# A change to a kernel

A Trainium2 kernel in raw Bass. Each change is traced through the code before it is run; then its result is given, and at the end why.

## The inputs

From the reference program:

~~~python
D_MODEL = 1024
BATCH = 1
SEQ = 256
DEPTH = 2
CHUNK = 64
Q_BLOCK = 128
MEM_LEN = 256
A_HEADS = 8
A_HEAD_DIM = 64
A_LEFT_CHUNKS = 8
A_BAND = (A_LEFT_CHUNKS + 1) * CHUNK
A_REL_MIN = -(CHUNK - 1)
A_REL_MAX = 256
A_REL_SIZE = A_REL_MAX - A_REL_MIN + 1
B_HEADS = 8
B_Q_LORA = 384
B_KV_LORA = 256
B_NOPE = 64
B_ROPE = 32
B_V = 64
ROPE_BASE = 10000.0
C_HEADS = 8
C_HEAD_DIM = 64
N_BRANCHES = 3
BRANCH_WIDTH = 512
A_COLS = 3 * A_HEADS * A_HEAD_DIM
B_COLS = B_Q_LORA + B_KV_LORA + B_ROPE
C_COLS = 3 * C_HEADS * C_HEAD_DIM
GATE_COLS = N_BRANCHES * D_MODEL
IN_COLS = A_COLS + B_COLS + C_COLS + C_HEADS + GATE_COLS
XA_HEADS = 4
XA_HEAD_DIM = 128
FFN_HIDDEN = ((8 * D_MODEL // 3 + 255) // 256) * 256
LN_EPS = 1e-5
RMS_EPS = 1e-6
CTX_LEN = 256
GRID_W = 64
A_WIDTH = 512
A_GROUPS = 4
CHUNK_2 = 128
B_QK_DIM = 64
B_V_DIM = 2 * B_QK_DIM
B_WIDTH = B_HEADS * B_V_DIM
QK_COLS = 2 * B_HEADS * B_QK_DIM
ROPE_THETA = 10000.0
C_WIDTH = 512
CONV_W = 3
N_BRANCH = 3
A_U = 0
def setup_inputs(seed=0):
    out = dict(first_inputs(seed))
    for name, value in second_inputs(seed + 1).items():
        if name != "x":
            out[name + "_2"] = value
    return out
def setup_inputs(seed=0):
    import zlib
    import numpy as np
    out = dict(_drawn_inputs(seed))
    spreads = {}
    factors = {'b_gate': 8.0,
     'b_q_norm': 8.0,
     'b_kv_norm': 8.0,
     'norm1_g_2': 4.497,
     'norm2_g_2': 18.791,
     'sgu_ln_g_2': 49.944,
     'sgu_b_2': 49.648,
     'q_norm_g_2': 29.551,
     'k_norm_g_2': 34.774,
     'lam_q1_2': 3.299,
     'lam_k1_2': 200.0,
     'lam_q2_2': 6.346,
     'lam_k2_2': 200.0,
     'subln_g_2': 200.0,
     'ffn_conv_b_2': 20.447}
    for name, (base, spread) in spreads.items():
        noise = np.random.default_rng([zlib.crc32(name.encode()), seed]).standard_normal(out[name].shape)
        drawn = base * np.exp(spread * noise) if base else spread * noise
        out[name] = __import__('jax').numpy.asarray(drawn.astype(out[name].dtype))
    for name, factor in factors.items():
        out[name] = (out[name] * factor).astype(out[name].dtype)
    return out
~~~

## The kernel

This version passes the check below. Parts that the changes do not touch are left out, as marked.

~~~python
from collections import Counter
from contextlib import ExitStack, contextmanager
import concourse.bass as bass
from concourse import mybir
F32, F32R, I32, BF16 = mybir.dt.float32, mybir.dt.float32r, mybir.dt.int32, mybir.dt.bfloat16
ALU, ACT, AX = mybir.AluOpType, mybir.ActivationFunctionType, mybir.AxisListType
P, D, T, L = 128, 1024, 256, 2
KD = D // P
CH = 512
SLOTS, UNIT = 4, 1024
FFN = 2816
NCH = FFN // 256
# ... lines 13 to 17 left out
QL, KVL, NH = 384, 256, 8
# ... lines 19 to 23 left out
C1 = dict(ident=0, ones=128, flip=256, mask=384, perm=896, invf=1024, sign=1025)
# ... lines 25 to 28 left out
class Count:
# ... lines 30 to 38 left out
    def next(self, sem, n=1, view=""):
        self.seen[(sem.name, view)] += n
        return self.value((sem.name, view))
    def ahead(self, sem, n=1, view=""):
        value = self.next(sem, n, view)
        self.seen[(sem.name, view)] -= n
        return value
    def skip(self, sem, n=1, view=""):
        self.seen[(sem.name, view)] += n
    @contextmanager
    def loop(self, count):
        me = (self.name, self.n)
        self.n += 1
        before = Counter(self.seen)
        with self.eng.Fori(0, count) as i:
            self.loops.append((i, self.strides.get(me, {})))
            yield i
            self.loops.pop()
        per = {k: v - before[k] for k, v in self.seen.items() if v != before[k]}
        self.found[me] = per
        for k, v in per.items():
            self.seen[k] = before[k] + v * count
def at(start, n):
    return slice(start, start + n) if isinstance(start, int) else bass.ds(start, n)
def build(nc, a, strides):
    found = {}
    with ExitStack() as ctx:
        def sb(name, words, dt=F32, parts=P):
            return ctx.enter_context(nc.sbuf_tensor(name, [parts, words], dt))
        x = sb("x", KD * T)
        in_hi, in_lo = sb("in_hi", KD * T, F32R), sb("in_lo", KD * T, F32R)
        Z = sb("Z", 72 * T)
        br_hi, br_lo = sb("br_hi", 16 * T, F32R), sb("br_lo", 16 * T, F32R)
# ... lines 72 to 75 left out
        probs = sb("probs", 4 * CH)
        ytok = sb("ytok", 2 * T)
        c1, c2 = sb("c1", NC1), sb("c2", NC2 + 4)
        cosE, sinE = sb("cosE", T), sb("sinE", T)
# ... lines 80 to 84 left out
        small = sb("small", 256)
# ... lines 86 to 90 left out
        lin = ctx.enter_context(nc.psum_tensor("lin", [P, 2, 2 * CH], F32))
        aux = ctx.enter_context(nc.psum_tensor("aux", [P, 4, CH], F32))
        def sem(name):
            return ctx.enter_context(nc.semaphore(name))
# ... lines 95 to 97 left out
        units_used = sem("units_used")
        x_ready = sem("x_ready")
        x_hi = sem("x_hi")
        inputs_ready = sem("inputs_ready")
# ... lines 102 to 109 left out
        proj_ready = sem("proj_ready")
        rope_in = sem("rope_in")
        rope_swap = sem("rope_swap")
        rope_done = sem("rope_done")
# ... lines 114 to 116 left out
        logf_ready = sem("logf_ready")
        f_bc = sem("f_bc")
        ftok_read = sem("ftok_read")
# ... lines 120 to 129 left out
        y_lo_done = sem("y_lo_done")
# ... lines 131 to 146 left out
        qk_ss = sem("qk_ss")
        qk_std = sem("qk_std")
        qk_norm = sem("qk_norm")
# ... lines 150 to 155 stand in the diff
        kv_landed = sem("kv_landed")
        lam_sum = sem("lam_sum")
        lam_exp = sem("lam_exp")
# ... lines 159 to 179 left out
        lin_free = [ctx.enter_context(nc.semaphore(f"lin_free{i}")) for i in range(2)]
        def zt(i, n=1):
            return Z[:, i * T:(i + n) * T]
        def zdyn(i, n=1, lo=0, hi=P):
            return Z[lo:hi, at(i * T, n * T)]
        def three(ap, n):
            return ap.rearrange("p (n t) -> p n t", n=n)
        def over(ap, n, parts=P):
            return ap.unsqueeze(1).to_broadcast([parts, n, T])
# ... lines 189 to 198 left out
        def chunk_units(unit, view, k, kn, kper, c, width=CH):
# ... lines 200 to 245 left out
        def second_units(unit, loop, l):
            k = l * KD
            for j in range(2):
                chunk_units(unit, w_in2, k, KD, 2, j * CH)
# ... lines 250 to 258 stand in the diff
            ffn_units(unit, loop, gu2, kview(a["ffn_down_2"]), l)
        def context_kv_units(unit, l):
# ... lines 261 to 273 left out
        def _(sp):
# ... lines 275 to 279 left out
            sp.dma_start(bforget[:, :], a["b_forget"].unsqueeze(0).to_broadcast([P, L * NH])).then_inc(bf_landed, 16)
# ... lines 281 to 307 left out
        def _(pool):
            t = Count(pool, "pool", strides, found)
            pool.sem_inc(lo_ready, SLOTS)
            n = [0]
            def lo_part(src):
# ... lines 313 to 315 left out
                pool.tensor_tensor(wlo[slot][:, :], raw[slot][:, :], whi[slot][:, :].bitcast(F32),
                                   ALU.subtract).then_inc(lo_ready, 1)
            def pass_slots(l):
                t.skip(raw_free, ADA_UNITS - SLOTS)
                for _ in range(SLOTS):
                    pool.wait_ge(raw_free, t.next(raw_free))
                    pool.sem_inc(lo_ready, 1)
# ... lines 323 to 325 left out
        def _(pe):
            t = Count(pe, "pe", strides, found)
            n = [0]
            ident, ones = c1[:, 0:128], c1[:, 128:256]
# ... lines 330 to 341 left out
            def feature_chunk(p, kn, kper, base=0, src=None, width=CH, tiles=((0, P), (P, P), (2 * P, P), (3 * P, P)), fresh=False):
                xh, xl = src or (in_hi, in_lo)
                pe.wait_ge(lin_free[p], t.next(lin_free[p]))
                for k0 in range(0, kn, kper):
                    if fresh and k0 in (0, KD // 2):
                        pe.wait_ge(inputs_ready, t.next(inputs_ready))
                    wh, wl = next_unit()
                    for k in range(k0, k0 + kper):
                        for j, (c, w) in enumerate(tiles):
                            c += (k - k0) * width
                            mm = product(lin[0:w, p, j * T:(j + 1) * T], wh[:, c:c + w], wl[:, c:c + w],
                                         tile(xh, base + k), tile(xl, base + k), k == 0 and j % 2 == 0, k == kn - 1)
                    mm.then_inc(units_used, 1)
# ... lines 355 to 358 left out
            def token_chunk(p, src=None):
                xh, xl = src or (in_hi, in_lo)
                pe.wait_ge(lin_free[p], t.next(lin_free[p]))
# ... lines 362 to 370 left out
            def wide(kn, src, fresh=False):
                xh, xl = src
                pe.wait_ge(lin_free[0], t.next(lin_free[0]))
                pe.wait_ge(lin_free[1], t.next(lin_free[1]))
                for k in range(kn):
                    if fresh and k in (0, KD // 2):
                        pe.wait_ge(inputs_ready, t.next(inputs_ready))
# ... lines 378 to 382 left out
            def feature_mean(out, src, ready, done):
                for k in range(KD):
                    if k % 4 == 0:
                        pe.wait_ge(ready, t.next(ready))
                    mm = pe.matmul(out, ones, src[:, k * T:(k + 1) * T], start=(k == 0), stop=(k == KD - 1))
                mm.then_inc(done, 1)
            def ffn():
                pe.wait_ge(inputs_ready, t.ahead(inputs_ready))
# ... lines 391 to 403 left out
                with t.loop(NCH // 2):
                    feature_chunk(1, KD, 2)
                    down(0)
                    feature_chunk(0, KD, 2)
                    down(1)
                pe.wait_ge(hid_lo, t.next(hid_lo))
                for k in range(2):
                    for half in range(2):
                        wh, wl = next_unit()
                        for c in range(4):
                            j = half * 4 + c
# ... lines 415 to 427 stand in the diff
                for u in units:
                    slot = n[0] % SLOTS
# ... lines 430 to 436 left out
            def modulation_trans():
                pe.wait_ge(lin_free[1], t.next(lin_free[1]))
                pe.wait_ge(mod_row, t.next(mod_row))
                for j in range(4):
                    mm = pe.matmul(lin[:, 1, 2 * j:2 * j + 2], ytok[0:2, j * P:(j + 1) * P], ident[0:2, 0:2],
                                   start=True, stop=True)
                mm.then_inc(mod_trans, 1)
            def head_fours(rows, rel=False):
                with t.loop(2) as i:
                    def scores(h):
# ... lines 447 to 454 stand in the diff
                            if rows == 64:
                                r, q = 64 * (h % 2), h // 2 * T + tt * P
                                mm = pe.matmul(out, k_st[r:r + 64, q:q + P], k_st[r:r + 64, (2 + h // 2) * T:(3 + h // 2) * T],
                                               start=True, stop=not rel)
                            else:
                                mm = pe.matmul(out, k_st[0:rows, h * T + tt * P:h * T + (tt + 1) * P],
                                               Z[0:rows, at(i * (4 * T) + (26 + h) * T, T)], start=True, stop=True)
                            if rel:
                                mm = pe.matmul(out, c1[:, C1["flip"]:C1["flip"] + P],
# ... lines 464 to 491 left out
            def head_pairs(pairs, rows, vbase, dv):
                with t.loop(pairs) as pair:
                    pe.wait_ge(y_lo_done, t.next(y_lo_done))
# ... lines 495 to 529 left out
            def first_layer():
# ... lines 531 to 541 left out
                feature_chunk(0, KD, 2)
                token_chunk(1)
                pe.wait_ge(lin_free[0], t.next(lin_free[0]))
                for k0 in range(0, KD, 4):
                    wh, wl = next_unit()
                    for k in range(k0, k0 + 4):
                        w = slice((k - k0) * NH, (k - k0 + 1) * NH)
                        for tt in range(2):
                            s = slice(k * T + tt * P, k * T + (tt + 1) * P)
# ... lines 551 to 556 stand in the diff
                    pe.wait_ge(lin_free[p], t.next(lin_free[p]))
                    for u in range(2):
                        wh, wl = next_unit()
                        for k in range(3):
                            for j in range(2):
                                c, o = k * 192 + j * 96, (2 * u + j) * T
# ... lines 563 to 568 stand in the diff
                    for u in range(2):
                        wh, wl = next_unit()
                        for k in range(2):
                            for j in range(2):
                                c, o = k * 256 + j * P, (2 * u + j) * T
                                product(lin[:, 1, o:o + T], wh[:, c:c + P], wl[:, c:c + P],
                                        tile(br_hi, 11 + k), tile(br_lo, 11 + k), k == 0 and j == 0, k == 1)
                            vh, vl = (three(w[:, k * 256:(k + 1) * 256], 2)[:, :, 64:128] for w in (wh, wl))
                            for tt in range(2):
                                s = slice((11 + k) * T + tt * P, (11 + k) * T + (tt + 1) * P)
# ... lines 579 to 614 stand in the diff
                feature_mean(aux[:, 3, 0:T], x, resid_ready, mean_ready)
                token_chunk(0, (br_hi, br_lo))
                feature_mean(aux[:, 2, 0:T], zt(32, 8), sq_ready, var_ready)
                feature_chunk(1, KD, 2, fresh=True)
                head_pairs(2, P, 28, P)
                pe.wait_ge(y_lo_done, t.ahead(y_lo_done))
                wide(4, (br_hi, br_lo))
# ... lines 622 to 639 left out
            def diff_heads(kts):
                def scores(n):
# ... lines 642 to 644 left out
                    pe.wait_ge(lin_free[tt], t.next(lin_free[tt]))
# ... lines 646 to 669 left out
            def second_layer(kts, rotate):
# ... lines 671 to 681 left out
                feature_chunk(1, KD, 2)
                qk_squares()
                for c in range(3):
                    feature_chunk(c % 2, KD, 2)
                    qk_partners(c, rotate)
                    qk_squares()
                feature_chunk(1, KD, 2)
                qk_partners(3, rotate)
                feature_chunk(0, KD, 2)
# ... lines 691 to 705 stand in the diff
                ffn()
            pe.sem_inc(raw_free, SLOTS)
            pe.sem_inc(units_used, SLOTS)
            t.skip(lo_ready, SLOTS)
# ... lines 710 to 729 left out
        def _(act):
            t = Count(act, "act", strides, found)
            n = [0]
            def hi_parts(count):
                for _ in range(count):
# ... lines 735 to 738 left out
                    act.activation(whi[slot][:, :], raw[slot][:, :], ACT.Copy).then_inc(hi_ready, 1)
# ... lines 740 to 745 left out
            def evacuate(p, units, dst, src=None, func=ACT.Copy):
                chunk_done(units)
                act.activation(dst, lin[:, p, :] if src is None else src, func).then_inc(lin_free[p], 1)
            def input_hi(dst, src):
                act.wait_ge(x_ready, t.next(x_ready))
                act.activation(dst, src, ACT.Copy).then_inc(x_hi, 1)
            def root(dst, src, done, scale, e):
                act.activation(dst, src, ACT.Sqrt, bias=eps[0:dst.shape[0], e:e + 1], scale=scale).then_inc(done, 1)
# ... lines 754 to 765 left out
            def head_fours():
                def exps(h):
# ... lines 768 to 772 left out
                    act.drain().then_inc(exp_done, 1)
                with t.loop(2):
                    exps(0)
                    for h in range(4):
# ... lines 777 to 779 left out
                        act.activation(probs[:, 2 * CH:3 * CH], aux[:, 2, :], ACT.Copy).then_inc(pt_ready, 1)
            def head_pairs(pairs):
                with t.loop(pairs):
                    for s in range(2):
                        act.wait_ge(maxed, t.next(maxed))
                        for tt in range(2):
                            c, o = 2 * s + tt, slice(s * CH + tt * T, s * CH + (tt + 1) * T)
                            act.activation(probs[:, o], aux[:, s, tt * T:(tt + 1) * T], ACT.Exp,
                                           bias=small[:, 132 + c:133 + c], accum_out=small[:, 136 + c:137 + c])
                        act.drain().then_inc(exp_done, 1)
# ... lines 790 to 807 stand in the diff
            def ffn(conv):
                def hidden(p, units):
# ... lines 810 to 818 left out
                    act.activation(br_hi[:, p * CH:(p + 1) * CH], zt(12 + 2 * p, 2), ACT.Copy).then_inc(hid_hi, 1)
# ... lines 820 to 824 left out
            def first_layer(l):
                for tt in range(2):
                    src = a["rel"][at(l * NH, NH), :]
                    win = bass.AP(src.tensor, src.offset + (129 - tt * P), [[1, P], [2 * T, NH], [1, T]])
                    act.dma_start(zt(50 + tt * NH, NH).rearrange("p (h t) -> p h t", h=NH), win).then_inc(bias_landed, 16)
# ... lines 830 to 834 left out
                act.drain()
# ... lines 836 to 843 left out
                evacuate(0, 2, small[:, 0:16], lin[:, 0, 0:16])
                act.drain().then_inc(f_raw, 1)
                act.wait_ge(f_abs, t.next(f_abs))
                act.activation(small[:, 64:80], small[:, 48:64], ACT.Exp, scale=-1.0)
                act.drain()
                act.activation(small[:, 80:96], small[:, 64:80], ACT.Ln, bias=eps[:, 2:3]).then_inc(f_log, 1)
# ... lines 850 to 855 stand in the diff
                                   ACT.Copy).then_inc(lin_free[1], 1)
                    act.activation(three2(zt(34, 4))[:, :, half * T:(half + 1) * T], three2(lin[:, 0, :])[:, :, 0:T],
                                   ACT.Copy).then_inc(lin_free[0], 1)
                act.drain().then_inc(proj_ready, 1)
                for _ in range(3):
                    head_fours()
                for sl in range(SLOTS):
# ... lines 863 to 869 stand in the diff
                consumed(8)
                evacuate(1, 4, zt(4, 4))
# ... lines 872 to 875 left out
                act.drain().then_inc(proj_ready, 1)
# ... lines 877 to 894 left out
            def qk_square(c):
                act.drain()
                act.activation(probs[:, 0:2 * CH], zt(8 + 4 * c, 4), ACT.Square).then_inc(qk_sq, 1)
# ... lines 898 to 900 left out
            def store_kv(l):
                act.drain().then_inc(v_stored, 1)
# ... lines 903 to 905 left out
            def diff_heads(kts):
                def exps(n):
                    p = n % 2
                    act.wait_ge(maxed, t.next(maxed))
                    for m in range(2):
                        i = act.activation(probs[:, (2 * p + m) * CH:(2 * p + m) * CH + kts * P],
                                           lin[:, p, m * CH:m * CH + kts * P], ACT.Exp,
                                           bias=stat(n, "minus")[:, m:m + 1], accum_out=stat(n, "total")[:, m:m + 1])
                    i.then_inc(lin_free[p], 1)
                    act.drain().then_inc(exp_done, 1)
                with t.loop(2):
                    exps(0)
                    for n in range(8):
# ... lines 919 to 921 left out
                        act.activation(probs_t[:, 0:kts * P], aux[:, 0, 0:kts * P], ACT.Copy).then_inc(pt_ready, 1)
            def second_layer(l, kts, rotate):
                act.dma_start(zt(60, 2), a["sgu_w"][at(l * P, P), :]).then_inc(sgu_landed, 16)
                act.dma_start(zt(62, 2), a["sgu_b"][at(l, 1), :].to_broadcast([P, CH])).then_inc(sgu_landed, 16)
                act.dma_start(zt(64), a["lam"][at(l, 1), :].to_broadcast([P, T])).then_inc(sgu_landed, 16)
# ... lines 927 to 930 left out
                act.activation(small[:, 18:20], small[:, 16:18], ACT.Exp).then_inc(lam_exp, 1)
                evacuate(0, 4, zt(0, 4), func=ACT.Gelu_apprx_tanh)
                evacuate(1, 4, zt(4, 4), func=ACT.Gelu_apprx_tanh)
                act.drain().then_inc(gelu_ready, 1)
# ... lines 935 to 952 left out
                act.drain().then_inc(proj_ready, 1)
                evacuate(1, 4, zt(24, 4))
                input_hi(br_hi[:, 12 * T:16 * T], zt(66, 4))
                evacuate(0, 4, zt(28, 4))
                if not rotate:
                    store_kv(0)
                diff_heads(kts)
                if not rotate:
# ... lines 961 to 970 stand in the diff
                ffn(True)
                consumed(4)
                act.wait_ge(resid2, t.next(resid2, 2))
            for p in range(2):
                act.sem_inc(lin_free[p], 1)
            act.wait_ge(c_landed, t.next(c_landed, 16))
            act.activation(silc[:, :], silc[:, :], ACT.Silu).then_inc(silu_c, 1)
            t.skip(units_used, SLOTS, "done")
            act.dma_start(zt(66, 4), a["const_z"]).then_inc(zconst_landed, 16)
            act.dma_start(ytok[0:96, 0:T].bitcast(I32), a["positions"].to_broadcast([96, T])).then_inc(pos_landed, 16)
# ... lines 981 to 983 left out
            for table in (sinE, cosE):
                act.wait_ge(rope_ang, t.next(rope_ang))
                act.activation(table[0:96, :], probs[0:96, 0:T], ACT.Sin).then_inc(rope_sin, 1)
# ... lines 987 to 1010 left out
        def _(dve):
            t = Count(dve, "dve", strides, found)
            settle = dve.drain
            def copy(dst, src):
                return dve.tensor_scalar(dst, src, 1.0, None, ALU.mult)
            def tt_(dst, a0, b0, op):
                return dve.tensor_tensor(dst, a0, b0, op)
            def skip(units):
                t.skip(units_used, units)
            def chunk_done(units):
                dve.wait_ge(units_used, t.next(units_used, units))
            def input_lo(dst, src, hi):
                dve.wait_ge(x_hi, t.next(x_hi))
                tt_(dst, src, hi.bitcast(F32), ALU.subtract).then_inc(inputs_ready, 1)
# ... lines 1025 to 1030 left out
            def split_halves(src, scale=None, shift=None):
                for h in range(2):
                    if scale:
                        scale(h)
                        settle()
                    if h == 1:
                        input_lo(in_lo[:, half(0)], src[:, half(0)], in_hi[:, half(0)])
                    if shift:
                        shift(h)
                    settle().then_inc(x_ready, 1)
                input_lo(in_lo[:, half(1)], src[:, half(1)], in_hi[:, half(1)])
            def pair(hi, lo, i, k):
                return hi[:, i * T:(i + k) * T], lo[:, i * T:(i + k) * T]
            def residual(units, src):
                chunk_done(units)
                for p in range(2):
                    xs = x[:, half(p)]
                    if src is None:
                        dve.scalar_tensor_tensor(xs, xs, ALPHA, lin[:, p, :], ALU.mult, ALU.add).then_inc(lin_free[p], 1)
# ... lines 1050 to 1066 left out
            def head_fours(stage, vbase, mask, y, mods):
                l, part = mods
                with t.loop(2) as i:
# ... lines 1070 to 1085 left out
                    def take(b):
# ... lines 1087 to 1091 left out
                        tt_(lo, src, hi.bitcast(F32), ALU.subtract).then_inc(y_lo_done, 1)
                    def modulation_row():
                        dve.wait_ge(raw_free, t.next(raw_free, 4))
                        copy(ytok[0:2, :], lin[0:2, 0, 0:CH]).then_inc(lin_free[0], 1)
                        settle().then_inc(mod_row, 1)
                    def modulation_bias(c):
                        dve.wait_ge(mod_trans, t.next(mod_trans))
                        bias = par2_all[:, at(i * 8 + (l * NP2 + (P2["ada_b"] + part * 16 + c * 4)), 4)]
                        tt_(mods_all[:, at(i * 16 + (l * 96 + (part * 32 + c * 8)), 8)].rearrange("p (t s) -> p t s", s=2),
                            lin[:, 1, 0:8].rearrange("p (t s) -> p t s", s=2),
                            bias.unsqueeze(2).to_broadcast([P, 4, 2]), ALU.add).then_inc(lin_free[1], 1)
                    stage(i)
                    copy(three(staged_v[:, :], 2), three(zt(vbase, 4), 2)[:, :, at(i * T, T)]).then_inc(staged, 1)
# ... lines 1105 to 1116 left out
            def head_pairs(pairs, stage, dv, y):
                with t.loop(pairs) as i:
# ... lines 1119 to 1138 left out
                    hi, lo = (b[:, at(i * (w * T) + y * T, w * T)] for b in (br_hi, br_lo))
                    copy(hi, aux[:, 0, 0:w * T])
                    settle()
                    tt_(lo, aux[:, 0, 0:w * T], hi.bitcast(F32), ALU.subtract).then_inc(y_lo_done, 1)
            def stage_paired(q, k):
                def stage(i):
                    dve.tensor_scalar(k_st[:, 0:2 * T], zdyn(i * 2 + q, 2), 64 ** -0.5, None, ALU.mult)
                    copy(k_st[:, 2 * T:4 * T], zdyn(i * 2 + k, 2))
                return stage
            def stage_latent(i):
                dve.tensor_scalar(k_st[0:96, :], zdyn(i * 4 + 18, 4, 0, 96), 96 ** -0.5, None, ALU.mult)
            def stage_memory(i, s, qd, kd):
                dve.wait_ge(proj_ready, t.ahead(proj_ready))
                dve.tensor_scalar(qd, zdyn(i * 2 + s), 128 ** -0.5, None, ALU.mult)
                return copy(kd, zdyn(i * 2 + (4 + s)))
            chunk_mask = c1[:, C1["mask"]:C1["mask"] + 2 * T]
            def mask_chunks(i, h, dst, src):
                tt_(dst, src, chunk_mask, ALU.add)
# ... lines 1157 to 1176 stand in the diff
                        par = cst[:, 16 * p:16 * p + 16]
                        copy(par, par2[:, at(j * 16 + P2["ffn_conv"], 16)])
                        settle()
# ... lines 1180 to 1193 left out
                        last.then_inc(lin_free[p], 1)
# ... lines 1195 to 1201 left out
                    tt_(h, zt(8 + 2 * p, 2), value, ALU.mult).then_inc(hid_f32, 1)
                    if conv:
                        settle()
                    else:
                        settle().then_inc(lin_free[p], 1)
                    dve.wait_ge(hid_hi, t.next(hid_hi))
                    tt_(br_lo[:, p * CH:(p + 1) * CH], h, br_hi[:, p * CH:(p + 1) * CH].bitcast(F32),
                        ALU.subtract).then_inc(hid_lo, 1)
# ... lines 1210 to 1214 left out
            def first_layer(l):
# ... lines 1216 to 1225 left out
                copy(Z[64:96, 17 * T:18 * T], Z[96:128, 17 * T:18 * T]).then_inc(rope_in, 1)
                dve.wait_ge(f_raw, t.next(f_raw))
                f, v, nv, av, ln, lf = (small[:, i:i + 16] for i in (0, 16, 32, 48, 80, 96))
                tt_(three(v, 2), three(f, 2), bforget[:, at(l * NH, NH)].unsqueeze(1).to_broadcast([P, 2, NH]), ALU.add)
                settle()
                dve.tensor_scalar(nv, v, -1.0, None, ALU.mult)
                settle()
                tt_(av, v, nv, ALU.max).then_inc(f_abs, 1)
                dve.tensor_scalar(small[:, 208:224], v, 0.0, None, ALU.min)
# ... lines 1235 to 1244 stand in the diff
                settle()
# ... lines 1246 to 1262 stand in the diff
                    for h in range(NH):
                        fk = zt(12 + h if h < 6 else 64 + h)
                        dve.scalar_tensor_tensor(zt(50 + tt * NH + h), fk, small[:, 112 + tt * NH + h:113 + tt * NH + h],
                                                        zt(68 + tt), ALU.subtract, ALU.subtract)
# ... lines 1267 to 1273 stand in the diff
                head_pairs(2, stage_memory, P, 0)
                t.skip(proj_ready)
                residual(16, None)
# ... lines 1277 to 1299 left out
            def gated_residual(units, gate, src):
                chunk_done(units)
                for k in range(KD):
# ... lines 1303 to 1305 left out
                    if k % 4 == 3:
                        if src is None:
                            i.then_inc(lin_free[k // 4], 1)
# ... lines 1309 to 1326 left out
            def diff_heads(kts):
                with t.loop(2) as i:
                    def stage(b):
                        for m in range(2):
# ... lines 1331 to 1333 left out
                            if kts == 4:
                                if b == 0 and m == 0:
                                    dve.wait_ge(kv_landed, t.ahead(kv_landed, 16))
# ... lines 1337 to 1368 left out
            def second_layer(l, stream, kts, rotate):
# ... lines 1370 to 1376 left out
                dve.tensor_reduce(small[:, 16:18], three(probs[:, 0:P], 2), AX.X, ALU.add).then_inc(lam_sum, 1)
# ... lines 1378 to 1409 left out
                dve.wait_ge(proj_ready, t.next(proj_ready))
# ... lines 1411 to 1442 left out
                dve.tensor_scalar(var, var, 2.0 ** 10 / P, RMS_EPS, ALU.mult, ALU.add).then_inc(yb_sum, 1)
                dve.wait_ge(yb_std, t.next(yb_std))
                dve.reciprocal(r, r)
                settle()
# ... lines 1447 to 1460 stand in the diff
                gated_residual(4, 40, aux)
            dve.memset(eps[:, 0:1], LN_EPS)
            dve.memset(eps[:, 1:2], RMS_EPS)
            dve.memset(eps[:, 2:4], 1.0)
            dve.memset(zero_w[:, :], 0.0)
            settle().then_inc(setup_done, 1)
            dve.sem_inc(y_lo_done, 1)
            t.skip(units_used, SLOTS)
            t.skip(raw_free, SLOTS)
            dve.wait_ge(par_landed, t.next(par_landed, 32))
            dve.wait_ge(bf_landed, t.next(bf_landed, 16))
            dve.wait_ge(const_landed, t.next(const_landed, 32))
            dve.wait_ge(x_landed, t.next(x_landed, 16))
            split_halves(x)
            dve.wait_ge(pos_landed, t.next(pos_landed, 16))
            ang, turns, r = probs[0:96, T:2 * T], probs[0:96, 2 * T:3 * T], probs[0:96, 0:T]
# ... lines 1477 to 1521 left out
def shape_constants():
    import numpy as np
    i = np.arange(P)
    c1 = np.zeros((P, NC1), np.float32)
# ... lines 1526 to 1534 left out
    c1[64:96, C1["invf"]] = np.tile(invf, 2)
# ... lines 1536 to 1553 left out
def kernel(**inputs):
# ... lines 1555 to 1560 left out
    c1, cz, c2 = shape_constants()
    one = [tiles(v[n]) for n in ("ln_mix_g", "ln_mix_b", "ln_xa_g", "ln_xa_b", "ln_ffn_g", "ln_ffn_b")]
    gate = tiles(v["b_gate"]).reshape(L, 3, P, 2, 4).transpose(0, 2, 3, 1, 4).reshape(L, P, 24)
# ... lines 1564 to 1600 left out
~~~

## The check

Each version is built for the chip and then run in the instruction-level simulator with its race detector on. The run must end, and the outputs must be finite and agree with the reference within bounds. A version can fail by a data race, a semaphore race, a deadlock, NaN or inf, wrong values, a read of memory that it has not written, or a refusal by the build. The simulator fills memory that was never written with NaN and refuses most reads of bytes that still belong to an earlier tile.

## Change 1, to the kernel above

~~~diff
--- before.py
+++ after.py
@@ -150,6 +150,7 @@
         qk_swap = sem("qk_swap")
         qk_done = sem("qk_done")
         v_stored = sem("v_stored")
+        uq_ready = sem("uq_ready")
         mod_row = sem("mod_row")
         mod_trans = sem("mod_trans")
         kv_sent = sem("kv_sent")
@@ -250,9 +251,8 @@
             for j in (0, 1, 2, 3, 6, 7, 8, 4, 5):
                 chunk_units(unit, w_in2, k, KD, 2, QK_COL + j * CH)
             mix = kview(a["w_mix_2"])
-            br = [(8, 4, 1), (12, 8, 2), (20, 4, 1)]
-            with loop(2) as d:
-                for n, (k0, kn, kper) in enumerate(br):
+            for n, k0, kn, kper in ((0, 8, 4, 1), (2, 20, 4, 1), (1, 12, 8, 2)):
+                with loop(2) as d:
                     chunk_units(unit, w_in2, k, KD, 2, d * CH + (GATE2_COL + n * D))
                     chunk_units(unit, mix, l * 24 + k0, kn, kper, d * CH)
             wide_units(unit, mix, l * 24, KD)
@@ -415,13 +415,13 @@
                             mm = product(aux[:, j // 2, (j % 2) * T:(j % 2 + 1) * T], wh[:, c * P:(c + 1) * P],
                                          wl[:, c * P:(c + 1) * P], tile(br_hi, k), tile(br_lo, k), False, k == 1)
                         mm.then_inc(units_used, 1)
-            def merge(bases, kns, ready, n):
+            def merge(branches, base, kn, ready, n):
                 with t.loop(2):
-                    for br in range(3):
+                    for br in range(branches):
                         feature_chunk(0, KD, 2)
                         if br == 0:
                             pe.wait_ge(ready, t.ahead(ready, n))
-                        feature_chunk(1, kns[br], kns[br] // 4, bases[br], (br_hi, br_lo))
+                        feature_chunk(1, kn, kn // 4, base + br * kn, (br_hi, br_lo))
             def modulation(units):
                 if units[0] == 0:
                     pe.wait_ge(lin_free[0], t.next(lin_free[0]))
@@ -447,8 +447,6 @@
                         if h == 0:
                             if rel:
                                 pe.wait_ge(bias_landed, t.ahead(bias_landed, 32))
-                                pe.wait_ge(rope_done, t.ahead(rope_done))
-                                pe.wait_ge(ftok_read, t.ahead(ftok_read))
                             pe.wait_ge(staged, t.next(staged))
                         for tt in range(2):
                             out = aux[:, h % 2, tt * T:(tt + 1) * T]
@@ -551,6 +549,10 @@
                             mm = token_product(lin[:, 0, tt * NH:(tt + 1) * NH], in_hi[:, s], in_lo[:, s], wh[:, w], wl[:, w],
                                                k == 0 and tt == 0, k == KD - 1)
                     mm.then_inc(units_used, 1)
+                perm = c1[:, C1["perm"]:C1["perm"] + P]
+                pe.wait_ge(rope_in, t.next(rope_in))
+                pe.matmul(aux[0:96, 2, 0:T], perm[0:96, 0:96], Z[0:96, 17 * T:18 * T],
+                          start=True, stop=True).then_inc(rope_swap, 1)
                 pe.wait_ge(inputs_ready, t.next(inputs_ready))
                 for half in range(2):
                     p = 1 - half
@@ -563,6 +565,26 @@
                                 mm = product(lin[0:96, p, o:o + T], wh[:, c:c + 96], wl[:, c:c + 96],
                                              tile(br_hi, 8 + k), tile(br_lo, 8 + k), k == 0 and j == 0, k == 2)
                         mm.then_inc(units_used, 1)
+                pe.wait_ge(logf_ready, t.next(logf_ready))
+                pe.wait_ge(lin_free[0], t.next(lin_free[0]))
+                pe.wait_ge(lin_free[1], t.next(lin_free[1]))
+                logf = small[:, 96:112]
+                for tt in range(2):
+                    for j in range(2):
+                        pe.matmul(aux[:, 3, tt * NH:(tt + 1) * NH], zt(66 + j)[:, tt * P:(tt + 1) * P],
+                                  logf[:, j * NH:(j + 1) * NH], start=(j == 0), stop=(j == 1))
+                for h in range(NH):
+                    for j in range(2):
+                        mm = pe.matmul(lin[:, h // 4, (h % 4) * T:(h % 4 + 1) * T],
+                                       logf[:, j * NH + h:j * NH + h + 1].to_broadcast([P, P]), zt(66 + j),
+                                       start=(j == 0), stop=(j == 1))
+                mm.then_inc(f_bc, 1)
+                pe.wait_ge(uq_ready, t.next(uq_ready))
+                pe.wait_ge(rope_done, t.next(rope_done))
+                pe.wait_ge(ftok_read, t.next(ftok_read))
+                for i in range(4):
+                    pe.matmul(aux[0:96, i, :], perm[0:96, 0:96], Z[0:96, (18 + 2 * i) * T:(20 + 2 * i) * T],
+                              start=True, stop=True).then_inc(rope_swap, 1)
                 for half in range(2):
                     pe.wait_ge(lin_free[1], t.next(lin_free[1]))
                     pe.wait_ge(lin_free[0], t.next(lin_free[0]))
@@ -579,36 +601,12 @@
                                 mm = token_product(lin[:, 0, tt * CH + u * P:tt * CH + (u + 1) * P],
                                                    br_hi[:, s], br_lo[:, s], vh, vl, k == 0 and u == 0, k == 1)
                         mm.then_inc(units_used, 1)
-                pe.wait_ge(logf_ready, t.next(logf_ready))
-                pe.wait_ge(lin_free[0], t.next(lin_free[0]))
-                pe.wait_ge(lin_free[1], t.next(lin_free[1]))
-                logf = small[:, 96:112]
-                for tt in range(2):
-                    for j in range(2):
-                        pe.matmul(aux[:, 3, tt * NH:(tt + 1) * NH], zt(66 + j)[:, tt * P:(tt + 1) * P],
-                                  logf[:, j * NH:(j + 1) * NH], start=(j == 0), stop=(j == 1))
-                for h in range(NH):
-                    for j in range(2):
-                        mm = pe.matmul(lin[:, h // 4, (h % 4) * T:(h % 4 + 1) * T],
-                                       logf[:, j * NH + h:j * NH + h + 1].to_broadcast([P, P]), zt(66 + j),
-                                       start=(j == 0), stop=(j == 1))
-                mm.then_inc(f_bc, 1)
-                perm = c1[:, C1["perm"]:C1["perm"] + P]
-                pe.wait_ge(rope_in, t.next(rope_in))
-                pe.matmul(aux[0:96, 2, 0:T], perm[0:96, 0:96], Z[0:96, 17 * T:18 * T],
-                          start=True, stop=True).then_inc(rope_swap, 1)
-                with t.loop(4) as i:
-                    pe.wait_ge(rope_done, t.next(rope_done))
-                    pe.matmul(aux[0:96, 2, :], perm[0:96, 0:96], zdyn(i * 2 + 18, 2, 0, 96),
-                              start=True, stop=True).then_inc(rope_swap, 1)
                 head_fours(64, True)
                 t.skip(bias_landed, 32)
-                t.skip(rope_done)
-                t.skip(ftok_read)
                 head_fours(96)
                 head_fours(64)
                 t.skip(lo_ready, SLOTS)
-                merge((0, 4, 8), (4, 4, 4), y_lo_done, 1)
+                merge(3, 0, 4, y_lo_done, 1)
                 wide(KD, (in_hi, in_lo), True)
                 pe.wait_ge(inputs_ready, t.next(inputs_ready))
                 feature_chunk(1, KD, 2, 0, (br_hi, br_lo))
@@ -691,15 +689,15 @@
                 token_chunk(1)
                 token_chunk(0)
                 diff_heads(kts)
+                merge(1, 0, 4, inputs_ready, 2)
+                merge(1, 12, 4, inputs_ready, 2)
                 pe.wait_ge(yb_norm, t.next(yb_norm))
-                pe.wait_ge(lin_free[0], t.next(lin_free[0]))
-                pe.wait_ge(lin_free[1], t.next(lin_free[1]))
                 for h in range(NH):
                     for tt in range(2):
-                        mm = pe.transpose(lin[:, h // 4, (h % 4) * T + tt * P:(h % 4) * T + (tt + 1) * P],
-                                          Z[:, tt * 4 * T + h * P:tt * 4 * T + (h + 1) * P], ident)
+                        c = h % 2 * T + tt * P
+                        mm = pe.transpose(aux[:, h // 2, c:c + P], Z[:, tt * 4 * T + h * P:tt * 4 * T + (h + 1) * P], ident)
                 mm.then_inc(yb_trans, 1)
-                merge((0, 4, 12), (4, KD, 4), inputs_ready, 3)
+                merge(1, 4, KD, inputs_ready, 3)
                 t.skip(inputs_ready, 3)
                 wide(KD, (in_hi, in_lo), True)
                 feature_mean(aux[:, 3, 0:T], zt(0, 8), sq_ready, var_ready)
@@ -790,18 +788,19 @@
                     for s in range(2):
                         act.wait_ge(trans_done, t.next(trans_done))
                         act.activation(probs[:, (2 + s) * CH:(3 + s) * CH], aux[:, 2, :], ACT.Copy).then_inc(pt_ready, 1)
-            def gates(bias):
+            def gates(branches, base, bias=False):
                 with t.loop(2):
                     if bias:
                         act.wait_ge(gate_bias, t.next(gate_bias))
-                    for br in range(3):
+                    for br in branches:
                         chunk_done(4)
+                        g = base + 4 * br
                         if bias:
                             for j in range(4):
-                                i = act.activation(zt(4 * br + j), lin[:, 0, j * T:(j + 1) * T], ACT.Sigmoid,
+                                i = act.activation(zt(g + j), lin[:, 0, j * T:(j + 1) * T], ACT.Sigmoid,
                                                    bias=gbias[:, 4 * br + j:4 * br + j + 1])
                         else:
-                            i = act.activation(zt(4 * br, 4), lin[:, 0, :], ACT.Sigmoid)
+                            i = act.activation(zt(g, 4), lin[:, 0, :], ACT.Sigmoid)
                         i.then_inc(lin_free[0], 1)
                         act.drain().then_inc(gates_ready, 1)
                         consumed(4)
@@ -850,6 +849,7 @@
                 for half in range(2):
                     p = 1 - half
                     evacuate(p, 2, Z[0:96, (18 + 4 * half) * T:(22 + 4 * half) * T], lin[0:96, p, :])
+                act.drain().then_inc(uq_ready, 1)
                 for half in range(2):
                     act.wait_ge(units_used, t.next(units_used, 2, "done"))
                     act.activation(Z[0:64, (26 + 4 * half) * T:(30 + 4 * half) * T], lin[0:64, 1, :],
@@ -863,7 +863,7 @@
                     t.skip(landed[sl], 16 * ADA_UNITS // SLOTS)
                 hi_parts(SLOTS)
                 act.dma_start(zt(20, 8), a["mem_t"]).then_inc(mem_landed, 16)
-                gates(True)
+                gates((0, 1, 2), 0, True)
                 halves_hi(zt(40, 8))
                 act.wait_ge(mem_landed, t.next(mem_landed, 16))
                 act.activation(br_hi[:, 0:8 * T], zt(20, 8), ACT.Copy).then_inc(x_hi, 1)
@@ -961,10 +961,12 @@
                     act.wait_ge(kv_sent, t.next(kv_sent, 16))
                 act.wait_ge(yb_sum, t.next(yb_sum))
                 act.activation(small[:, 176:192], small[:, 160:176], ACT.Sqrt, scale=2.0 ** -16).then_inc(yb_std, 1)
+                gates((0,), 32)
+                gates((2,), 32)
                 act.wait_ge(yb_trans, t.next(yb_trans))
-                act.activation(br_hi[:, 4 * T:12 * T], lin[:, :, :].rearrange("p a b -> p (a b)"), ACT.Copy,
+                act.activation(br_hi[:, 4 * T:12 * T], aux[:, :, :].rearrange("p a b -> p (a b)"), ACT.Copy,
                                scale=small[:, 20:21]).then_inc(yb_hi, 1)
-                gates(False)
+                gates((1,), 32)
                 halves_hi(zt(12, 8))
                 consumed(8)
                 rms_squares(True)
@@ -1157,20 +1159,19 @@
             def mask_forget(i, h, dst, src):
                 bias = three(zt(50, 16), 2)[:, :, at(i * (4 * T) + h * T, T)]
                 tt_(three(dst, 2), three(src, 2), bias, ALU.subtract)
-            def merge(acc, tmp):
+            def merge(branches, base, acc, tmp, bias=False):
                 with t.loop(2) as d:
-                    if acc == 40:
+                    if bias:
                         copy(gbias[:, :], par1[:, at(d * 12 + P1["b_gate"], 12)]).then_inc(gate_bias, 1)
                     out = zdyn(d * 4 + acc, 4)
-                    for br in range(3):
+                    for br in branches:
                         dve.wait_ge(gates_ready, t.next(gates_ready))
                         chunk_done(8)
-                        tt_(out if br == 0 else zt(tmp, 4), lin[:, 1, :], zt(4 * br, 4), ALU.mult).then_inc(lin_free[1], 1)
+                        tt_(out if br == 0 else zt(tmp, 4), lin[:, 1, :], zt(base + 4 * br, 4), ALU.mult).then_inc(lin_free[1], 1)
                         settle()
                         if br:
                             tt_(out, out, zt(tmp, 4), ALU.add)
                             settle()
-                split_halves(zt(acc, 8))
             def ffn(conv):
                 def hidden(p, units, j):
                     if conv:
@@ -1235,10 +1236,7 @@
                 settle()
                 dve.wait_ge(f_log, t.next(f_log))
                 tt_(lf, small[:, 208:224], ln, ALU.subtract).then_inc(logf_ready, 1)
-                dve.wait_ge(f_bc, t.next(f_bc))
-                copy(small[:, 112:128], aux[:, 3, 0:16]).then_inc(ftok_read, 1)
                 dve.wait_ge(rope_swap, t.next(rope_swap))
-                dve.wait_ge(proj_ready, t.next(proj_ready))
                 kr = Z[64:96, 17 * T:18 * T]
                 tt_(probs[64:96, 0:T], aux[64:96, 2, 0:T], sinE[64:96, :], ALU.mult)
                 tt_(probs[64:96, T:2 * T], kr, cosE[64:96, :], ALU.mult)
@@ -1246,17 +1244,21 @@
                 tt_(kr, probs[64:96, 0:T], probs[64:96, T:2 * T], ALU.add).then_inc(rope_done, 1)
                 settle()
                 dve.tensor_scalar(three(Z[64:96, 26 * T:34 * T], NH), over(kr, NH, 32), 1.0, None, ALU.mult)
-                with t.loop(4) as i:
-                    q = zdyn(i * 2 + 18, 2, 0, 96)
-                    tt_(three(probs[0:96, CH:2 * CH], 2), three(q, 2), over(cosE[0:96, :], 2, 96), ALU.mult)
-                    dve.wait_ge(rope_swap, t.next(rope_swap))
-                    tt_(three(probs[0:96, 0:CH], 2), three(aux[0:96, 2, :], 2), over(sinE[0:96, :], 2, 96), ALU.mult)
-                    settle()
-                    tt_(q, probs[0:96, 0:CH], probs[0:96, CH:2 * CH], ALU.add).then_inc(rope_done, 1)
-                    settle()
+                settle()
+                dve.wait_ge(f_bc, t.next(f_bc))
+                copy(small[:, 112:128], aux[:, 3, 0:16]).then_inc(ftok_read, 1)
                 copy(zt(12, 4), lin[:, 0, :]).then_inc(lin_free[0], 1)
                 copy(zt(16, 2), lin[:, 1, 0:2 * T])
                 copy(zt(70, 2), lin[:, 1, 2 * T:4 * T]).then_inc(lin_free[1], 1)
+                for i in range(4):
+                    q = Z[0:96, (18 + 2 * i) * T:(20 + 2 * i) * T]
+                    dve.wait_ge(rope_swap, t.next(rope_swap))
+                    tt_(three(probs[0:96, 0:CH], 2), three(aux[0:96, i, :], 2), over(sinE[0:96, :], 2, 96), ALU.mult)
+                    tt_(three(probs[0:96, CH:2 * CH], 2), three(q, 2), over(cosE[0:96, :], 2, 96), ALU.mult)
+                    settle()
+                    tt_(q, probs[0:96, 0:CH], probs[0:96, CH:2 * CH], ALU.add)
+                    settle()
+                dve.wait_ge(proj_ready, t.next(proj_ready))
                 head_fours(stage_paired(0, 4), 8, mask_chunks, 0, (l, 0))
                 head_fours(stage_latent, 34, mask_chunks, 4, (l, 1))
                 for tt in range(2):
@@ -1267,7 +1269,8 @@
                 settle()
                 head_fours(stage_paired(38, 42), 46, mask_forget, 8, (l, 2))
                 skip(40)
-                merge(40, 36)
+                merge((0, 1, 2), 0, 40, 36, True)
+                split_halves(zt(40, 8))
                 input_lo(br_lo[:, 0:8 * T], zt(20, 8), br_hi[:, 0:8 * T])
                 residual(8, None)
                 layer_norm(P1["ln_mix_g"], P1["ln_mix_b"], aux[:, 3, 0:T])
@@ -1447,14 +1450,17 @@
                 tt_(r, r, ok, ALU.mult)
                 settle()
                 tt_(y, y, r.unsqueeze(2).to_broadcast([P, 16, P]), ALU.mult).then_inc(yb_norm, 1)
+                skip(44)
+                merge((0,), 32, 12, 24)
+                merge((2,), 32, 12, 24)
                 dve.wait_ge(yb_hi, t.next(yb_hi))
                 for p in range(2):
                     o = slice((4 + 4 * p) * T, (8 + 4 * p) * T)
-                    dve.scalar_tensor_tensor(br_lo[:, o], lin[:, p, :], small[:, 20:21], br_hi[:, o].bitcast(F32),
-                                             ALU.mult, ALU.subtract).then_inc(lin_free[p], 1)
+                    src = aux[:, 2 * p:2 * p + 2, :].rearrange("p a b -> p (a b)")
+                    dve.scalar_tensor_tensor(br_lo[:, o], src, small[:, 20:21], br_hi[:, o].bitcast(F32), ALU.mult, ALU.subtract)
                 settle().then_inc(inputs_ready, 1)
-                skip(44)
-                merge(12, 24)
+                merge((1,), 32, 12, 24)
+                split_halves(zt(12, 8))
                 gated_residual(8, 16, None)
                 rms_modulate(1, 24)
                 ffn(True)
~~~

### Trace

1. Hunks in order.
- `uq_ready` is a new semaphore.
- The weight stream of the second layer's branches becomes three `loop(2)` passes, in the order n=0, 2, 1.
- PE `merge` takes a branch count, a tile base and one `kn`.
- `head_fours` loses its waits on `rope_done` and `ftok_read`.
- In the first layer on PE, the k-rope swap moves before the uq chunks. The forget broadcast (`lin`, `aux[3]`) and four unrolled q swaps (`aux[0..3]`) move between uq and kv.
- In the second layer on PE, two single-branch merges go before the transposes, which now write `aux` in place of `lin`. A third merge follows them.
- ACT `gates` takes branches and a base (Z tiles 32 and up in the second layer). ACT also signals `uq_ready` and reads `aux` for `yb_hi`.
- DVE `merge` takes branches and a base, and its `split_halves` moves to the callers. The rope and forget reads are reordered. The `br_lo` write reads `aux` and no longer frees `lin`.

2. Does the weight order match its consumers?
- SP, n=0: 4 gate units (8/2), then 4 mix units (4/1), twice. n=2: rows from 20, 4+4. n=1: rows from 12, kn 8, kper 2, so 4+4.
- PE runs `merge(1, 0, 4...)`, `merge(1, 12, 4...)` and `merge(1, 4, KD...)`, with kper 1, 1 and 2.
- Each trip uses 8 units, a multiple of `SLOTS` = 4, so slot numbers repeat per trip. The order agrees, and ACT's `chunk_done(4)`/`consumed(4)` and DVE's `chunk_done(8)` agree with it.

3. First layer: can PE stall at the moved `rope_in`?
- DVE signals `rope_in` before waiting on `f_raw`, then does `f_abs`, `f_log`, `logf_ready`, and only then waits on `rope_swap`.
- PE has already issued the forget chunk and needs only `rope_in`. The producers inside DVE's omitted start are not visible.
- PE next does uq, then waits on `logf_ready` and both `lin_free`. ACT frees both with the uq evacuations, and `f_log` precedes them on ACT.
- DVE then does `rope_done`, waits on `f_bc`, does `ftok_read` and frees `lin` 0 and 1. PE's first kv half takes those. No cycle shows in the printed lines.

4. Are the q swaps fed and protected?
- `act.drain().then_inc(uq_ready, 1)` follows both uq evacuations into tiles 18..25, and PE waits for it. DVE reads `q` only after `rope_swap`, so it inherits that order.
- `aux[2]` held the k swap, whose DVE read precedes `rope_done`. `aux[3]` held the forget totals, read before `ftok_read`. PE waits on both.
- Swap i goes to bank i while DVE reads an earlier bank, so no bank is shared. `rope_swap` rises 1+4 times and DVE takes 1+4.

5. What replaces the waits removed from `head_fours`? Scores write `aux[h % 2]`. PE waits on `staged`, which DVE raises in `head_fours` after the rope loop with its `settle()`. The `aux` reads are finished by then, and `rope_done` is now produced once and taken once. Closed.

6. Does `copy(zt(16, 2), ...)` destroy the rotated k in tile 17? The broadcast into tiles 26..33 on partitions 64..95 comes first, followed by `settle()`. PE's read of tile 17 ended before `rope_swap`. Tiles 12..16 feed `br_hi`/`br_lo` through lines partly left out, but PE's uq chunks wait on `inputs_ready` first. Nothing printed contradicts the move.

7. Second layer, transposes into `aux`.
- `c = h % 2 * T + tt * P` with bank `h // 2`: h=0 fills columns 0..255 of bank 0, h=1 columns 256..511, h=7 the end of bank 3. All four banks are filled exactly.
- ACT and DVE may read PSUM. DVE's instruction takes one PSUM tensor and one SBUF tensor, which the PSUM page allows.
- PE drops one wait on each `lin_free`, and DVE drops one increment on each, so the counts balance.
- The next `aux[3]` write waits on `sq_ready`, after the third merge has waited on `inputs_ready`, which DVE raises after its read.

8. Is there a deadlock around `yb_trans`? DVE passes `yb_norm`, then merges branches 0 and 2, then waits on `yb_hi`. ACT does the gates of 0 and 2, then waits on `yb_trans`. PE does merges 0 and 2, then the transposes. All three agree.

9. Are the new gate tiles safe from one trip to the next? This is the loop whose shape changed, so both trips are run for `gates((0,), 32)`.
- ACT, d=0: `chunk_done(4)`, write `zt(32, 4)`, increment `lin_free[0]`, `gates_ready`, `consumed(4)`. ACT, d=1: `chunk_done(4)`, write `zt(32, 4)` again. The tile does not depend on d.
- DVE, d=0: wait on `gates_ready`, `chunk_done(8)`, then `tt_(out ..., lin[:, 1, :], zt(base + 4 * br, 4), ALU.mult)`, which reads `zt(32, 4)` and then increments `lin_free[1]`.
- PE, d=0: gate chunk in `lin[0]`, mix chunk in `lin[1]`. PE, d=1: `feature_chunk(0, KD, 2)` waits only on `lin_free[0]`, then on weights.

10. Question: what holds ACT's second write behind DVE's first read?
- ACT's `chunk_done(4)` at d=1 needs PE's second gate chunk. That chunk needs `lin_free[0]`, which ACT itself raised at d=0. The wait `pe.wait_ge(ready, t.ahead(ready, n))` comes after the gate chunk and names a count already met.
- DVE's release is `lin_free[1]`. PE waits for it only in the d=1 mix chunk, after the d=1 gate chunk.
- `consumed` is partly left out, but its name and the printed weight path involve units, raw slots, ACT and Pool; nothing printed there comes from DVE's multiply.
- So DVE's read at d=0 and ACT's write at d=1 have no ordering chain. The overview page states that engines run in parallel and synchronise only through semaphores.

11. Did the earlier form carry that order?
- With three branches in one trip, tile `4 * br` was rewritten only after two other branches. PE's mix chunk of branch 1 waited on the `lin_free[1]` raised by DVE's branch 0 multiply, so the next trip's gate followed it.
- In the first layer `gates((0, 1, 2), 0, True)` keeps that chain. The single-branch loops break it for tiles 32..35, 40..43 and 36..39 alike.

12. Remaining places. Accumulation is right: branch 0 writes `out`, branches 2 and 1 go through `zt(24, 4)`. `inputs_ready` at 2, 2 and then 3 fits the skip of 3. Store traffic is behind `kv_sent` on ACT before any gate.

13. Weighing: the missing order between ACT's d=1 gate write and DVE's d=0 gate read exists on every schedule as an absent edge, even where timing leaves the values right. The race detector is expected to report it in the second layer's first single-branch merge. Nothing earlier in the printed lines should fail, so the forecast is a data race.

Verdict before the run: it fails with a data race (chance of passing: 7 in 100).

### Result

The version failed with a data race.

~~~text
RaceCondition: Single-core race (core 0)
WRITE(Z) without proper synchronization with prior op READ(Z) which is DVE instruction #973, but this WRITE is only synchronized with DVE instructions through #969.
Prior Instruction I-18164 : DVE TensorTensor out=[dt.float32@Z_set:R[DVE_tmp_18173][[18432, 128], [1, 1024]]] in=[dt.float32@lin_set+1024:[[2048, 128], [1, 1024]], dt.float32@Z_set+8192:[[18432, 128], [1, 1024]]] op=AluOpType.mult  update:S[lin_free1]++1
Current Instruction I-15363 : ACT Activation wait:S[units_used]>=R[Activation_tmp_15358] out=[dt.float32@Z_set+8192:[[18432, 128], [1, 1024]]] in=[dt.float32@lin_set:[[2048, 128], [1, 1024]], 0, 1, 0] func=ActivationFunctionType.Sigmoid  update:S[lin_free0]++1
~~~

## Trying a fix

Step 10 found this: ACT's WRITE I-15363 of Z+8192 (tile 32) is synchronized with DVE only through #969, short of multiply #973, I-18164. A repair must put `lin_free[1]` before each trip's gate chunk; PE `merge` covers all three single-branch passes.

~~~diff
--- before.py
+++ after.py
@@ -418,4 +418,5 @@
             def merge(branches, base, kn, ready, n):
                 with t.loop(2):
+                    pe.wait_ge(lin_free[1], t.ahead(lin_free[1]))
                     for br in range(branches):
                         feature_chunk(0, KD, 2)
~~~

DVE's multiply raises `lin_free[1]`, PE waits before the next trip's gate matmuls, and `units_used` carries that order to ACT. `ahead` consumes no count: the mix chunk still takes it. The multiply needs only the earlier gate and mix chunks, so no cycle shows. Three-branch trips gain the same wait harmlessly. The remaining risk is a fault the race hid, in tiles 36..43 or the moved transposes, whose neighbours are partly left out; passing is likely. Chance of passing: 84 in 100.

The patched version passed the check.

The pass bears out the missing order; the patched version was not run on a chip. The fault is cured with more order than needed: the next trip's gate chunk now waits for DVE's multiply, giving up that overlap, and three-branch trips wait too. "The multiply needs only the earlier gate and mix chunks" is false: DVE also waits on `gates_ready` from ACT. "A repair must put `lin_free[1]` before each trip's gate chunk" is too strong: a wait for DVE's multiply on ACT itself, between `chunk_done(4)` and the write, would give the missing order without holding the gate chunk. The rest of the change stands; the printed lines show no second place to mend.

## Why change 1 failed

The rule comes from the code and the message: ACT's write needs a wait chain back to DVE's last read of the tile. In the three-branch loop the next branch's mix chunk supplied it (for the last branch, that of branch 0 in the next trip), since PE took DVE's release there before it reached the gate chunk that rewrites the tile.

On a chip the overview page calls unsynced concurrent access a real hazard. DVE could multiply by the wrong half's gate; whether timing would hide it was not run.

The trace in hindsight. The forecast was right. Step 10 decided it, with step 9's two trips; step 11 named the old protection correctly.

One part of step 10 is a guess: the definition of `consumed` is not printed, only its calls, and the step argues from its name. The message settles it: ACT had no synchronization with that DVE read.

Steps 3 and 6 rest partly on left-out lines. The patched version keeps the rope reordering and the transposes into `aux` as the change wrote them, so its pass clears those doubts as far as the check reaches.

Step 11 extended the gap to tiles 40..43 and 36..39. The run stopped before it could report them; the patched version still uses them, behind the same wait.

To carry over. When a loop over several branches is split into one loop per branch, recheck each fixed buffer rewritten on every trip: a release that was waited for in another branch's chunk may now be waited for only after the rewrite.
